# Forgetting attention: per-head stacked hi/lo value operand and softmax normalisation moved after the value product

A Trainium2 kernel in Tile, reviewed for correctness before it was run.

## The reference

~~~python
import jax, jax.numpy as jnp
from jax import lax
import numpy as np
D_MODEL = 1024
BATCH = 1
SEQ = 512
DEPTH = 2
RET_HEADS = 4
RET_DK = 128
RET_DV = 128
FOX_HEADS = 8
FOX_DH = 64
D_FF = 2816
CHUNK = 128
Q_BLOCK = 128
ROPE_BASE = 10000.0
EPS = 1e-6
RET_QK = RET_HEADS * RET_DK
RET_V = RET_HEADS * RET_DV
FOX_W = FOX_HEADS * FOX_DH
IN_SPLITS = (RET_QK, RET_QK, RET_V, RET_V, FOX_W, FOX_W, FOX_W, FOX_HEADS, D_MODEL, D_MODEL)
IN_COLS = sum(IN_SPLITS)
kernel_name = "hybrid_retention_forgetting_attention_macaron"
def rmsnorm(x, g):
    xf = x.astype(jnp.float32)
    y = xf * lax.rsqrt(jnp.mean(xf * xf, axis=-1, keepdims=True) + EPS)
    return (y * g.astype(jnp.float32)).astype(x.dtype)
def swiglu(h, w_in, w_out):
    gu = h @ w_in
    a, b = gu[..., :D_FF], gu[..., D_FF:]
    return (jax.nn.silu(a) * b) @ w_out
def split_cols(p):
    outs = []
    off = 0
    for w in IN_SPLITS:
        outs.append(p[..., off:off + w])
        off += w
    return outs
def to_heads(t, n_heads):
    b, s, _ = t.shape
    return t.reshape(b, s, n_heads, -1).transpose(0, 2, 1, 3)
def from_heads(t):
    b, h, s, d = t.shape
    return t.transpose(0, 2, 1, 3).reshape(b, s, h * d)
def rope(t):
    s, d = t.shape[2], t.shape[3]
    inv = jnp.power(ROPE_BASE, -jnp.arange(0, d, 2, dtype=jnp.float32) / d)
    ang = jnp.arange(s, dtype=jnp.float32)[:, None] * inv[None, :]
    cos, sin = jnp.cos(ang), jnp.sin(ang)
    tf = t.astype(jnp.float32)
    t1, t2 = tf[..., : d // 2], tf[..., d // 2:]
    return jnp.concatenate([t1 * cos - t2 * sin, t1 * sin + t2 * cos], axis=-1).astype(t.dtype)
def retention_chunkwise(q, k, v):
    in_dtype = v.dtype
    q = q.astype(jnp.float32)
    k = k.astype(jnp.float32) * (q.shape[-1] ** -0.5)
    v = v.astype(jnp.float32)
    b, h, s, dk = q.shape
    dv = v.shape[-1]
    n = s // CHUNK
    log_gamma = jnp.log1p(-jnp.exp2(-5.0 - jnp.arange(h, dtype=jnp.float32)))
    idx = jnp.arange(CHUNK, dtype=jnp.float32)
    diff = idx[:, None] - idx[None, :]
    decay_intra = jnp.where(diff >= 0, jnp.exp(log_gamma[:, None, None] * jnp.maximum(diff, 0.0)), 0.0)
    xi = jnp.exp(log_gamma[:, None] * (idx + 1.0))
    zeta = jnp.exp(log_gamma[:, None] * (CHUNK - 1.0 - idx))
    gamma_c = jnp.exp(log_gamma * CHUNK)
    qc = q.reshape(b, h, n, CHUNK, dk)
    kc = k.reshape(b, h, n, CHUNK, dk)
    vc = v.reshape(b, h, n, CHUNK, dv)
    scores = jnp.einsum('bhncd,bhnsd->bhncs', qc, kc) * decay_intra[None, :, None]
    inner = jnp.einsum('bhncs,bhnse->bhnce', scores, vc)
    kv = jnp.einsum('bhncd,bhnce->bhnde', kc * zeta[None, :, None, :, None], vc)
    def step(state, kv_n):
        return gamma_c[None, :, None, None] * state + kv_n, state
    _, state_prev = lax.scan(step, jnp.zeros((b, h, dk, dv), jnp.float32), jnp.moveaxis(kv, 2, 0))
    state_prev = jnp.moveaxis(state_prev, 0, 2)
    cross = jnp.einsum('bhncd,bhnde->bhnce', qc * xi[None, :, None, :, None], state_prev)
    return (inner + cross).reshape(b, h, s, dv).astype(in_dtype)
def forgetting_attention(q, k, v, log_f):
    b, h, s, d = q.shape
    c = jnp.cumsum(log_f, axis=-1)
    kpos = jnp.arange(s)
    scale = d ** -0.5
    n_blocks = s // Q_BLOCK
    def block(i):
        start = i * Q_BLOCK
        qb = lax.dynamic_slice_in_dim(q, start, Q_BLOCK, axis=2)
        cb = lax.dynamic_slice_in_dim(c, start, Q_BLOCK, axis=2)
        qpos = start + jnp.arange(Q_BLOCK)
        logits = jnp.einsum('bhqd,bhkd->bhqk', qb, k).astype(jnp.float32) * scale
        logits = logits + (cb[..., :, None] - c[..., None, :])
        logits = jnp.where(kpos[None, :] <= qpos[:, None], logits, -1e30)
        p = jax.nn.softmax(logits, axis=-1)
        return jnp.einsum('bhqk,bhkd->bhqd', p.astype(v.dtype), v)
    out = lax.map(block, jnp.arange(n_blocks))
    return jnp.moveaxis(out, 0, 2).reshape(b, h, s, d)
def mixing_sublayer(h, w_in, b_forget, ret_norm, w_o_ret, w_o_fox, w_out):
    proj = h @ w_in
    rq, rk, rv, rg, fq, fk, fv, ff, gate_r, gate_f = split_cols(proj)
    ret = retention_chunkwise(rope(to_heads(rq, RET_HEADS)), rope(to_heads(rk, RET_HEADS)), to_heads(rv, RET_HEADS))
    retf = ret.astype(jnp.float32)
    retf = retf * lax.rsqrt(jnp.mean(retf * retf, axis=-1, keepdims=True) + EPS)
    ret = from_heads(retf.astype(h.dtype)) * ret_norm
    y_ret = (jax.nn.silu(rg) * ret) @ w_o_ret
    log_f = jax.nn.log_sigmoid((ff + b_forget).astype(jnp.float32))
    fox = forgetting_attention(to_heads(fq, FOX_HEADS), to_heads(fk, FOX_HEADS), to_heads(fv, FOX_HEADS),
                               log_f.transpose(0, 2, 1))
    y_fox = from_heads(fox) @ w_o_fox
    merged = jax.nn.sigmoid(gate_r) * y_ret + jax.nn.sigmoid(gate_f) * y_fox
    return merged @ w_out
def setup_inputs(seed: int = 0) -> dict:
    key = jax.random.key(seed)
    ks = jax.random.split(key, 16)
    f32 = jnp.float32
    def nrm(k, shape, fan_in):
        return jax.random.normal(k, shape, f32) * (fan_in ** -0.5)
    def gain(k, shape):
        return 1.0 + 0.02 * jax.random.normal(k, shape, f32)
    return {
        "x": jax.random.normal(ks[0], (BATCH, SEQ, D_MODEL), f32),
        "norm_ffn1": gain(ks[1], (DEPTH, D_MODEL)),
        "w_ffn1_in": nrm(ks[2], (DEPTH, D_MODEL, 2 * D_FF), D_MODEL),
        "w_ffn1_out": nrm(ks[3], (DEPTH, D_FF, D_MODEL), D_FF),
        "norm_mix": gain(ks[4], (DEPTH, D_MODEL)),
        "w_in": nrm(ks[5], (DEPTH, D_MODEL, IN_COLS), D_MODEL),
        "b_forget": jax.random.uniform(ks[6], (DEPTH, FOX_HEADS), f32, minval=1.0, maxval=4.0),
        "ret_norm": gain(ks[7], (DEPTH, RET_V)),
        "w_o_ret": nrm(ks[8], (DEPTH, RET_V, D_MODEL), RET_V),
        "w_o_fox": nrm(ks[9], (DEPTH, FOX_W, D_MODEL), FOX_W),
        "w_out": nrm(ks[10], (DEPTH, D_MODEL, D_MODEL), D_MODEL),
        "norm_ffn2": gain(ks[11], (DEPTH, D_MODEL)),
        "w_ffn2_in": nrm(ks[12], (DEPTH, D_MODEL, 2 * D_FF), D_MODEL),
        "w_ffn2_out": nrm(ks[13], (DEPTH, D_FF, D_MODEL), D_FF),
        "norm_final": gain(ks[14], (D_MODEL,)),
    }
def reference(x, norm_ffn1, w_ffn1_in, w_ffn1_out, norm_mix, w_in, b_forget, ret_norm,
              w_o_ret, w_o_fox, w_out, norm_ffn2, w_ffn2_in, w_ffn2_out, norm_final):
    for l in range(DEPTH):
        x = x + 0.5 * swiglu(rmsnorm(x, norm_ffn1[l]), w_ffn1_in[l], w_ffn1_out[l])
        h = rmsnorm(x, norm_mix[l])
        x = x + mixing_sublayer(h, w_in[l], b_forget[l], ret_norm[l], w_o_ret[l], w_o_fox[l], w_out[l])
        x = x + 0.5 * swiglu(rmsnorm(x, norm_ffn2[l]), w_ffn2_in[l], w_ffn2_out[l])
    return rmsnorm(x, norm_final)
_drawn_inputs = setup_inputs
def setup_inputs(seed=0):
    import zlib
    import numpy as np
    out = dict(_drawn_inputs(seed))
    spreads = {}
    factors = {'norm_ffn1': 3.833,
     'norm_mix': 2.747,
     'ret_norm': 6.456,
     'norm_ffn2': 5.226,
     'norm_final': 2.872}
    for name, (base, spread) in spreads.items():
        noise = np.random.default_rng([zlib.crc32(name.encode()), seed]).standard_normal(out[name].shape)
        drawn = base * np.exp(spread * noise) if base else spread * noise
        out[name] = __import__('jax').numpy.asarray(drawn.astype(out[name].dtype))
    for name, factor in factors.items():
        out[name] = (out[name] * factor).astype(out[name].dtype)
    return out
~~~

## The kernel before

This version passed the check below.

Parts that the change does not touch are left out, as marked.

~~~python
from contextlib import ExitStack
import concourse.bass as bass
from concourse import mybir
from concourse._compat import with_exitstack
F32 = mybir.dt.float32
FR = mybir.dt.float32r
AF = mybir.ActivationFunctionType
ALU = mybir.AluOpType
AX = mybir.AxisListType
PSUM = bass.MemoryType.PSUM
DRAM = bass.MemoryType.DRAM
P = 128
T = 512
D = 1024
KD = D // P
TB = T // P
DEPTH = 2
DFF = 2816
NFF = DFF // P
FF_PARTS = (((0, 4), (4, 4)), ((8, 4), (12, 4)), ((16, 2), (18, 4)))
FF_FIRST = (((2, 4),), ((6, 4), (10, 4)), ((14, 4), (18, 4)))
FF_PAIRED = (((0, 4), (4, 2)), ((6, 4), (10, 4)), ((14, 4), (18, 4)))
RH = 4
FH = 8
FD = 64
EPS = 1e-6
NEG = -1e30
C_RQ, C_RK, C_RV, C_RG = 0, 512, 1024, 1536
C_FQ, C_FK, C_FV, C_FF = 2048, 2560, 3072, 3584
C_GR, C_GF = 3592, 4616
SLOTS = {
    "x": 8, "g": 6, "r": 3, "a": 8, "p": 3, "t": 5,
}
PAIRS = {"xh": 8, "v": 4, "o": 4, "y": 4, "qk": 4}
WB = 3
# ... lines 36 to 60 left out
):
    nc = tc.nc
    V, S, G, PE = nc.vector, nc.scalar, nc.gpsimd, nc.tensor
    const = ctx.enter_context(tc.tile_pool(name="const", bufs=1))
    wp = ctx.enter_context(tc.tile_pool(name="wp", bufs=1))
    sp = ctx.enter_context(tc.tile_pool(name="sp", bufs=1))
    tp = ctx.enter_context(tc.tile_pool(name="tp", bufs=2))
    dp = ctx.enter_context(tc.tile_pool(name="dp", bufs=2, space=DRAM))
    ps = ctx.enter_context(tc.tile_pool(name="ps", bufs=1, space=PSUM))
    def st(tag, name, dt=F32):
        return sp.tile([P, T], dt, tag=tag, bufs=SLOTS[tag], name=name)
    def st2(tag, name, dt=FR):
        return sp.tile([P, 2 * T], dt, tag=tag, bufs=PAIRS[tag], name=name)
    def hl(tag, name):
        t = st2(tag, name)
        return t[:, 0:T], t[:, T:2 * T]
    def wide(name, dt=F32):
        return sp.tile([P, 10 * P], dt, tag="wide", bufs=3, name=name)
    def small(shape, name, dt=F32, bufs=2):
        return tp.tile(shape, dt, tag=name, bufs=bufs, name=name)
    def pst(tag, bufs, name):
        return ps.tile([P, T], F32, tag=tag, bufs=bufs, name=name)
    def acc(name, other=False):
        return pst("lg", 2, name) if other else pst("acc", 3, name)
    def load(dst, src):
        nc.sync.dma_start(dst, src)
    ident = const.tile([P, P], F32, name="ident")
    load(ident, c_ident)
    NV = 6 * KD + DEPTH * 4
    gcol = const.tile([P, P], F32, name="gcol")
    ncol = const.tile([P, P], F32, name="ncol")
    ones = const.tile([P, 1], F32, name="ones")
    G.memset(ones, 1.0)
    mhalf = const.tile([P, TB], F32, name="mhalf")
    G.memset(mhalf, -0.5)
    mask = const.tile([P, P], F32, name="mask")
# ... lines 97 to 124 left out
    sqa = [None, None]
    def split(src, hi, lo, lo_eng=None):
        S.copy(hi, src)
        (lo_eng or V).tensor_tensor(out=lo, in0=src, in1=hi.bitcast(F32), op=ALU.subtract)
    def rows(w, r0, r1, c0, c1):
        return w[r0:r1, c0:c1].rearrange("(k p) c -> p k c", p=P)
    def halves(nm, dims, idx):
        n = dims[0] * dims[1]
        res = []
        for i, a in enumerate(idx):
            h = wp.tile([P, 1024], FR, tag="wH", bufs=WB, name=f"wH_{nm}{i}")
            lo = wp.tile([P, 1024], FR, tag="wL", bufs=WB, name=f"wL_{nm}{i}")
# ... lines 137 to 142 left out
    def staged(nm, parts, nk, nc_):
        w = wp.tile([P, 2048], F32, tag="wst", bufs=2, name=f"wst_{nm}")
# ... lines 145 to 148 left out
    ALL = slice(None)
# ... lines 150 to 153 left out
    def cols2(w, c, r0=0, r1=D):
        return [(ALL, ALL, rows(w, r0, r1, c, c + 2 * P))]
    def mm3(o, wh, wl, mh, ml, first, last):
        PE.matmul(o, wh, mh, start=first, stop=False)
        PE.matmul(o, wh, ml, start=False, stop=False)
        PE.matmul(o, wl, mh, start=False, stop=last)
    def proj(o, w, mvH, mvL, k0=0, nk=KD, first=True, last=True):
        h, lo = w
        for k in range(nk):
# ... lines 163 to 196 left out
    FORM_TAGS = ("y",) * 2 + ("xh",) * 8 + ("o",) * 4
    FIRST_TAGS = ("y",) * 2 + ("o",) * 4 + ("v",) * 4 + ("qk",) * 4
    tags = [None]
    def scaled(h, lo, src, g):
        S.activation(h, src, AF.Copy, scale=g)
        V.scalar_tensor_tensor(
            out=lo, in0=src, scalar=g, in1=h.bitcast(F32), op0=ALU.mult, op1=ALU.subtract
        )
    def prep_forms(n, l, k):
# ... lines 206 to 208 left out
        square(xs[k + 4], 2 * k + 1)
    def prep_blocks(n, l, k, first=False):
        if k == 0:
            tags[0] = iter(FIRST_TAGS if first else FORM_TAGS)
# ... lines 213 to 253 left out
    def to_dram(cols, n, nm):
# ... lines 255 to 258 left out
        d = dp.tile([n, P], F32, tag=f"d{n}", name=f"{nm}_d")
# ... lines 260 to 265 left out
    def flat(d):
        return d.rearrange("(o b) t -> o (b t)", o=1)
    def rstd(src, count, nm, tag="pt", bufs=2):
        o = pst(tag, bufs, f"{nm}s")
        for b in range(TB):
# ... lines 271 to 283 left out
    U_TAGS = ("g",) * 3 + ("p",) + ("a",) * 4
# ... lines 285 to 293 left out
    def wtile(w, i):
        tag = w if i % 4 else "y"
        pool, bufs = (wp, WB) if i % 4 else (sp, PAIRS["y"])
        return pool.tile([P, 1024], FR, tag=tag, bufs=bufs, name=f"{w}_{i}")
    ring = [0]
    def ffn_group(w, f, n, todo, rtok, aside):
# ... lines 300 to 305 left out
        def place(nm, tag=None):
            tag = tag or places[nm]
            nm = f"{nm}_{f}"
            if tag == "wst":
                t = wp.tile([P, 2048], F32, tag="wst", bufs=2, name=f"wst_{nm}")
# ... lines 311 to 320 left out
        def plain(ts, r, c):
            for s, t in enumerate(ts):
                load(*piece(ts, r, c, s))
            return ts
        def summed(ts, r0, c0, r1, c1):
            for s, t in enumerate(ts):
                load(*piece(ts, r0, c0, s))
# ... lines 328 to 374 left out
        Y = [acc("Y0"), pst("po", 1, "Y1")]
        step("A12", "b21", Y, True)
        X = [acc("X0"), acc("X1")]
# ... lines 378 to 381 left out
        for q in range(2):
            S.copy(c1[q], X[q][:, 0:cw])
            V.tensor_tensor(out=c1[q], in0=Y[q][:, 0:cw], in1=c1[q], op=ALU.subtract)
        more("S1", "A11", "A11")
        step("S1A11", "m2", X, False)
        for go in todo[1:]:
            go()
        d = halves_of(wide("d"))
        for q in range(2):
            S.copy(d[q], X[q][:, 0:cw])
        with tc.issue_after(last_mm[0]):
            r = rtok()
        W = [acc("W0", True), acc("W1", True)]
        step("S1", "m1", W, True)
        for q in range(2):
            S.activation(c1[q], c1[q], AF.Silu, scale=r[:, q:q + 1])
        step("S3", "m3", X, False)
        e = [st("t", f"e{q}")[:, 0:cw] for q in range(2)]
        for q in range(2):
            S.copy(e[q], X[q][:, 0:cw])
            V.tensor_tensor(out=e[q], in0=e[q], in1=W[q][:, 0:cw], op=ALU.subtract)
        more("S1A11", "A12", "A12")
        step("S1A11A12", "b22", W, False)
        for q in range(2):
            V.tensor_tensor(out=d[q], in0=W[q][:, 0:cw], in1=d[q], op=ALU.subtract)
            S.activation(d[q], d[q], AF.Silu, scale=r[:, 2 + q:3 + q])
            V.scalar_tensor_tensor(
                out=d[q], in0=e[q], scalar=r[:, 2 + q:3 + q], in1=d[q],
                op0=ALU.mult, op1=ALU.mult,
            )
        step("A22", "m4", X, False)
        for q in range(2):
            V.scalar_tensor_tensor(
# ... lines 415 to 418 left out
    def turned(ub, j, u):
        o = pst("pt", 2, "uT")
        for b in range(TB):
            PE.transpose(o[:, b * P:(b + 1) * P], ub[b][:, j * P:(j + 1) * P], ident)
        tag = U_TAGS[len(u)]
        h, lo = st(tag, "uH", FR), st(tag, "uL", FR)
        split(o, h, lo)
        u.append((h, lo))
    def ffn_in(rtok, w, groups, aside, u):
        todo = []
        ring[0] = 0
        for i, (f, n) in enumerate(groups):
            ub = ffn_group(w, f, n, todo, rtok, aside if i == 0 else None)
            todo = [
                lambda ub=ub, js=js: [turned(ub, j, u) for j in js]
# ... lines 434 to 436 left out
    def ffn_plain(w, mk):
        u, sil = [], []
        cha = mk(w, 0)
        chb = mk(w, DFF, True)
        for k in range(4):
            prep_blocks(0, 0, k, True)
        for k in range(2):
            prep_sums(0, 0, k)
        rtok = rpow(sums(), D, "x")
        R = bcast(flat(to_dram(rtok, TB, "r")), "r", "R")
        for jj in range(2):
# ... lines 448 to 452 left out
            S.activation(s, t, AF.Silu)
            sil.append(s)
        for jj in range(2):
            o = acc("pb", True)
            proj(o, chb[jj], xH, xL)
            t = st("t", "t2")
            V.tensor_tensor(out=t, in0=o, in1=R, op=ALU.mult)
            V.tensor_tensor(out=t, in0=t, in1=sil[jj], op=ALU.mult)
            h, lo = st(U_TAGS[jj], "uH", FR), st(U_TAGS[jj], "uL", FR)
            split(t, h, lo)
            u.append((h, lo))
        for k in range(2, 4):
            prep_sums(0, 0, k)
        return u, rtok
    def lazy(make):
        got = []
        def get():
            if not got:
                got.append(make())
            return got[0]
        return get
    def ffn(l, which, w_i, w_o, done, paired, first=None):
        rtok = lazy(lambda: rstd(sqa[0], D, "x"))
        parts = FF_FIRST if first else FF_PAIRED if paired else FF_PARTS
        new_places(("xh",) * 4 if first else ("v", "v", "qk", "qk"))
        for pi, groups in enumerate(parts):
            last = pi == len(parts) - 1
            u = []
            if first and pi == 0:
                u, rt = ffn_plain(w_i[l], first)
                rtok = lambda: rt
            todo = ffn_in(
                rtok, w_i[l], groups, "a" if pi == 0 and (first or which == 2) else None, u
            )
            if first and pi == 0:
# ... lines 488 to 492 left out
            for mi in range(KD // 2):
                ms = (mi, mi + 4) if last and paired else (2 * mi, 2 * mi + 1)
                os_ = [acc("po", mi % 2 == 1) for _ in range(2)]
                r0 = f0 * P
                wt = staged(f"o{which}{l}_{f0}_{mi}", [], nf, 2 * P)
                if ms[1] == ms[0] + 1:
                    load(wt, rows(w_o[l], r0, r0 + nf * P, ms[0] * P, (ms[1] + 1) * P))
                else:
                    for jj in range(2):
                        c = slice(jj * P, (jj + 1) * P)
                        load(wt[:, :, c], rows(w_o[l], r0, r0 + nf * P, ms[jj] * P, (ms[jj] + 1) * P))
                for k0, k1 in ((0, n0), (n0, nf)):
                    nk = k1 - k0
                    h, lo = (
                        wp.tile([P, 1024], FR, tag=t, bufs=WB, name=f"{t}_o")[:, 0:nk * 2 * P]
                        .rearrange("p (k c) -> p k c", k=nk) for t in ("wH", "wL")
                    )
                    split(wt[:, k0:k1], h, lo)
                    if mi == 0:
                        for go in todo[0 if k0 == 0 else 1:1 if k0 == 0 else 2]:
                            go()
                    for jj in range(2):
                        c = slice(jj * P, (jj + 1) * P)
                        if mi == 0 and k0:
                            assert len(u) == nf
                        proj(
                            os_[jj], (h[:, :, c], lo[:, :, c]),
                            [x[0] for x in u[k0:k1]], [x[1] for x in u[k0:k1]],
                            nk=nk, first=k0 == 0, last=k1 == nf,
                        )
                for jj in range(2):
                    m = ms[jj]
                    V.scalar_tensor_tensor(
                        out=xs[m], in0=os_[jj], scalar=0.5, in1=xs[m],
                        op0=ALU.mult, op1=ALU.add,
                    )
                    if last and not paired:
# ... lines 530 to 532 left out
    def ffn_last(l, w_i, w_o):
        rtok = lazy(lambda: rstd(sqa[0], D, "x"))
        new_places(("v", "v", "qk", "qk"))
        xt = [[None, None] for _ in range(TB)]
        gf = []
        def turn():
            for n in range(2):
                for b in range(TB):
                    xt[b][n] = st("x" if n else "r" if b < 3 else "p", f"xt{b}{n}")
                    o = pst("pt", 2, "xtp")
                    for m in range(4):
                        PE.transpose(
                            o[:, m * P:(m + 1) * P], xs[n * 4 + m][:, b * P:(b + 1) * P], ident
                        )
                    S.copy(xt[b][n], o)
            for n in range(2):
                g = st("x", f"gf{n}")
                load(
                    g, norm_final[n * T:(n + 1) * T].rearrange("(o d) -> o d", o=1).to_broadcast([P, T])
                )
                gf.append(g)
        def add(b, n, o, c0=0, c1=T):
            xv = xt[b][n][:, c0:c1]
            V.scalar_tensor_tensor(
                out=xv, in0=o, scalar=0.5, in1=xv, op0=ALU.mult, op1=ALU.add
            )
            return xv
        ss = [small([P, 4], f"ss{b}", bufs=1) for b in range(TB)]
        def added(b, n, o, c0=0, c1=T, col=0):
            xv = add(b, n, o[:, 0:c1 - c0], c0, c1)
            sq = st("a", "sqf")
            S.activation(sq[:, c0:c1], xv, AF.Square, accum_out=ss[b][:, col:col + 1])
            eng = G if b < TB - 1 else V
            eng.tensor_tensor(out=xv, in0=xv, in1=gf[n][:, c0:c1], op=ALU.mult)
        def finish(b, cols):
            s1 = small([P, 1], "s1")
            V.tensor_reduce(out=s1, in_=ss[b][:, 0:cols], op=ALU.add, axis=AX.X)
            r1 = rpow(s1, D, "f")
            for n in range(2):
                if n == 0:
                    S.activation(xt[b][n], xt[b][n], AF.Copy, scale=r1)
                else:
                    V.tensor_scalar(
# ... lines 576 to 578 left out
        def units(f0, nf, n):
            for k0 in range(0, nf, 4):
# ... lines 581 to 586 left out
                for i in range(0, nk, 2):
# ... lines 588 to 590 left out
                    ring[0] += 1
                    split(w[:, i:i + 2], h, lo)
                    yield k0 + i, h, lo
        for pi, groups in enumerate(FF_PARTS):
            last = pi == len(FF_PARTS) - 1
            u = []
            todo = ffn_in(rtok, w_i[l], groups, None if pi else "a", u)
            f0, nf = groups[0][0], sum(n for _, n in groups)
            def product(o, b, unit, c0=0, c1=T):
                k, h, lo = unit
                bs = slice(b * P, (b + 1) * P)
                for i in range(2):
                    uh, ul = (x[:, bs] for x in u[k + i])
                    hh, ll = h[:, i, c0:c1], lo[:, i, c0:c1]
                    PE.matmul(o, uh, hh, start=k + i == 0, stop=False)
                    PE.matmul(o, uh, ll, start=False, stop=False)
                    PE.matmul(o, ul, hh, start=False, stop=k + i == nf - 1)
            if pi == 0:
                turn()
            for n in range(2):
                if last and n == 1:
                    break
                os_ = [acc(f"po{b}", b % 2 == n) for b in range(TB)]
                for unit in units(f0, nf, n):
                    if todo:
                        todo.pop(0)()
                    for b in range(TB):
                        product(os_[b], b, unit)
                for b in range(TB):
                    if last:
                        added(b, 0, os_[b])
                    else:
                        add(b, n, os_[b])
        kept = list(units(f0, nf, 1))
        os_ = [acc(f"pz{b}", b % 2 == 1) for b in range(2)]
        for unit in kept:
            for b in range(2):
                product(os_[b], b, unit)
        for b in range(2):
            added(b, 1, os_[b], col=1)
            finish(b, 2)
        for b in range(2, TB):
            cs = ((0, T),) if b < TB - 1 else ((0, T // 2), (T // 2, T))
            for i, (c0, c1) in enumerate(cs):
                o = acc(f"pz{b}{i}", (b + i) % 2 == 1)
                for unit in kept:
                    product(o[:, 0:c1 - c0], b, unit, c0, c1)
                added(b, 1, o, c0, c1, col=1 + i)
            finish(b, 1 + len(cs))
    def mix(l):
        w = w_in[l]
        def vproj(c0, nm):
            vH, vL = [], []
            os_ = []
            def part(q):
                if q == 0:
                    os_.extend(acc(f"pv{b}", b == TB - 1) for b in range(TB))
                r0 = q * T
                n = f"{nm}{l}{q}"
                wt = staged(n, [(ALL, ALL, rows(w, r0, r0 + T, c0, c0 + T))], 4, T)
                for i, wh in enumerate(halves(n, (2, T), [wt[:, 0:2], wt[:, 2:4]])):
                    for b in range(TB):
                        proj_tok(os_[b], b, wh, q * 4 + 2 * i, 2, KD - 1, xH, xL)
                if q == 1:
                    for b in range(TB):
                        h, lo = hl("v", "v")
                        S.activation(h, os_[b], AF.Copy, scale=rtok[:, b:b + 1])
                        V.scalar_tensor_tensor(
                            out=lo, in0=os_[b], scalar=rtok[:, b:b + 1], in1=h.bitcast(F32),
                            op0=ALU.mult, op1=ALU.subtract,
                        )
                        vH.append(h)
                        vL.append(lo)
            return vH, vL, [lambda: part(0), lambda: part(1)]
        fvH, fvL, fv_units = vproj(C_FV, "fv")
        rvH, rvL, rv_units = vproj(C_RV, "rv")
        cd = dp.tile([FH, T], F32, tag="dc", name="c_d")
        def forget():
            wf = small([P, KD, FH], "wf")
            load(wf, rows(w, 0, D, C_FF, C_FF + FH))
            bf = small([FH, 1], "bf")
            load(bf, b_forget[l].rearrange("(h o) -> h o", o=1))
            ws = []
            for q in range(2):
                t = st("a", "wfs", FR)
                G.memset(t.bitcast(F32), 0.0)
                t = t.rearrange("p (k c) -> p k c", k=4)
                split(wf[:, 4 * q:4 * q + 4], t[:, :, 0:FH], t[:, :, 32:32 + FH])
                ws.append(t)
            of = pst("po", 1, "of")
            for k in range(KD):
                wk = ws[k // 4][:, k % 4]
                PE.matmul(of, wk, xH[k], start=k == 0, stop=False)
                PE.matmul(of, wk, xL[k], start=False, stop=k == KD - 1)
            z = st("t", "z")[0:FH]
            V.tensor_copy(z, of[32:32 + FH])
            V.tensor_tensor(out=z, in0=of[0:FH], in1=z, op=ALU.add)
            V.tensor_tensor(out=z, in0=z, in1=R[0:FH], op=ALU.mult)
            V.tensor_scalar(out=z, in0=z, scalar1=bf, scalar2=None, op0=ALU.add)
            lz = st("t", "lz")[0:FH]
            V.scalar_tensor_tensor(out=lz, in0=z, scalar=-1.0, in1=z, op0=ALU.mult, op1=ALU.min)
            S.activation(lz, lz, AF.Exp)
            S.activation(lz, lz, AF.Ln, bias=1.0)
            V.scalar_tensor_tensor(out=z, in0=z, scalar=0.0, in1=lz, op0=ALU.min, op1=ALU.subtract)
            one = st("a", "one")[0:FH]
            G.memset(one, 1.0)
            V.tensor_tensor_scan(lz, one, z, 0.0, ALU.mult, ALU.subtract)
            load(cd, lz)
        oH, oL = [None] * 4, [None] * 4
        qs, ks = {}, {}
        def fqk(p):
            got = []
            def fq():
                got.extend(pair(
                    f"fqk{l}{p}",
                    [(ALL, slice(0, P), rows(w, 0, D, C_FQ + p * P, C_FQ + (p + 1) * P)),
                     (ALL, slice(P, 2 * P), rows(w, 0, D, C_FK + p * P, C_FK + (p + 1) * P))],
                ))
                o = acc("pq")
                proj(o, got[0], xH, xL)
                q = st("t", "qt")
                V.scalar_tensor_tensor(
                    out=q, in0=o, scalar=FD ** -0.5, in1=R, op0=ALU.mult, op1=ALU.mult
                )
                qp = hl("qk", "q")
                for hh in range(2):
                    qq = qp[hh]
                    a, b = slice(hh * 64, hh * 64 + 64), slice(64 - hh * 64, 128 - hh * 64)
                    S.copy(qq[a], q[a])
                    G.tensor_tensor(out=qq[b], in0=q[a], in1=qq[a].bitcast(F32), op=ALU.subtract)
                    qs[2 * p + hh] = qq
            def fk():
                o = acc("pk")
                proj(o, got[1], xH, xL)
                for hh in range(2):
                    a = slice(hh * 64, hh * 64 + 64)
                    kd = st("t", f"kd{hh}")
                    for b in (slice(0, 64), slice(64, 128)):
                        V.tensor_tensor(out=kd[b], in0=o[a], in1=R[a], op=ALU.mult)
                    k1, k2 = hl("qk", f"k{hh}")
                    split(kd, k1, k2, G)
                    ks[2 * p + hh] = (k1, k2)
            return [fq, fk]
        soft, pos = {}, {}
        last_exp = []
        def probs(h, i):
            if i == 0:
                neg, diag = bcast(cd[h:h + 1], "a", f"neg{h}"), st("a", f"diag{h}")
                G.tensor_tensor(
                    out=diag.rearrange("p (b t) -> p b t", b=TB),
                    in0=neg.rearrange("p (b t) -> p b t", b=TB),
                    in1=mask.unsqueeze(1).to_broadcast([P, TB, P]), op=ALU.add,
                )
                soft[h] = (wide(f"pr{h}"), neg, diag)
            pr, neg, diag = soft[h]
            k1, k2 = ks[h]
            n = (i + 1) * P
            ts_ = slice(i * P, n)
            lg = pst("lg", 2, "lg")
            PE.matmul(lg[:, :n], qs[h][:, ts_], k1[:, :n], start=True, stop=False)
            PE.matmul(lg[:, :n], qs[h][:, ts_], k2[:, :n], start=False, stop=True)
            o0 = i * (i + 1) // 2 * P
            e = pr[:, o0:o0 + n]
            mn = small([P, 1], "mn", bufs=4)
            low = 3.0e38
            for c0, c1, add in ((0, i * P, neg), (i * P, n, diag)):
                if c1 > c0:
                    V.tensor_tensor_reduce(
                        out=e[:, c0:c1], in0=lg[:, c0:c1], in1=add[:, c0:c1], op0=ALU.add,
                        op1=ALU.min, scale=-1.0, scalar=low, accum_out=mn,
                    )
                    low = mn
            ls = small([P, 1], "ls", bufs=4)
            ins = S.activation(e, e, AF.Exp, bias=mn, scale=-1.0, accum_out=ls)
            last_exp[:] = [ins.ins]
            rl = small([P, 1], "rl", bufs=4)
            V.reciprocal(rl, ls)
            S.activation(e, e, AF.Copy, scale=rl)
        def weigh(h, j):
            p, hh = h // 2, h % 2
            pr = soft[h][0]
            n = T - j * P
            pt = pst("pt", 2, "ptr")
            for i in range(j, TB):
                o0 = (i * (i + 1) // 2 + j) * P
                PE.transpose(pt[:, (i - j) * P:(i - j + 1) * P], pr[:, o0:o0 + P], ident)
            pH, pL = st("a", "pH", FR), st("a", "pL", FR)
            split(pt[:, :n], pH[:, :n], pL[:, :n])
            if j == 0:
                pos[h] = pst("po", 1, "po")
            po = pos[h]
            vs = slice(p * P, (p + 1) * P)
            mm3(
                po[:, j * P:], fvH[j][:, vs], fvL[j][:, vs], pH[:, :n], pL[:, :n],
                j == 0, j == TB - 1,
            )
            if j == TB - 1:
                if hh == 0:
                    oH[p], oL[p] = hl("o", "o")
                r = slice(hh * 64, hh * 64 + 64)
                split(po[r], oH[p][r], oL[p][r])
        gates = {}
        def gated(o, tag, nm):
            t = st(tag, nm)
            V.tensor_tensor(out=t, in0=o, in1=R, op=ALU.mult)
            return t
        def gate(gi, m0):
            got = []
            def one(jj):
                if jj == 0:
                    c0 = (C_GR, C_GF)[gi]
                    got.extend(pair(f"g{l}{gi}{m0}", cols2(w, c0 + m0 * P)))
                o = acc("pg")
                proj(o, got[jj], xH, xL)
                gates[gi, m0 + jj] = gated(o, "g", "gt")
            return [lambda: one(0), lambda: one(1)]
        rot = []
        rqks = {}
        sgs = {}
        yH, yL = [None] * RH, [None] * RH
        def rqk(h):
            got = []
            def one(n):
                if not rot:
                    for nm, src in (("CR", c_cos), ("SR", c_sin)):
                        t = st("r", nm)
                        load(t, src)
                        G.tensor_tensor(out=t, in0=t, in1=R, op=ALU.mult)
                        rot.append(t)
                CR, SR = rot
                if n == 0:
                    got.extend(pair(
                        f"rqk{l}{h}",
                        [(ALL, slice(0, P), rows(w, 0, D, C_RQ + h * P, C_RQ + (h + 1) * P)),
                         (ALL, slice(P, 2 * P), rows(w, 0, D, C_RK + h * P, C_RK + (h + 1) * P))],
                    ))
                o = acc("prq")
                proj(o, got[n], xH, xL)
                a, bb = st("t", "ra"), st("t", "rb")
                V.tensor_tensor(out=a, in0=o, in1=CR, op=ALU.mult)
                V.tensor_tensor(out=bb[0:64], in0=o[64:128], in1=SR[64:128], op=ALU.mult)
                V.tensor_tensor(out=bb[64:128], in0=o[0:64], in1=SR[0:64], op=ALU.mult)
                G.tensor_tensor(out=a, in0=a, in1=bb, op=ALU.add)
                hi, lo = hl("qk", "rq")
                split(a, hi, lo, G)
                rqks[h, n] = (hi, lo)
            return [lambda: one(0), lambda: one(1)]
# ... lines 838 to 847 left out
        def retain(h):
            env = {}
            def score(j):
                if j == 0:
                    for hn in (h, h + 1):
                        if hn < RH and hn not in decs:
                            decs[hn] = st("a", "dec")
                            load(decs[hn], c_decay[:, hn])
                    env["ro"] = pst("po", 1, "ro")
                (qH, qL), (kH, kL) = rqks[h, 0], rqks[h, 1]
                js = slice(j * P, (j + 1) * P)
                n = T - j * P
                sc = pst("lg", 2, "sc")
                mm3(sc[:, :n], kH[:, js], kL[:, js], qH[:, j * P:], qL[:, j * P:], True, True)
                s = st("a", "s")
                V.tensor_tensor(out=s[:, :n], in0=sc[:, :n], in1=decs[h][:, :n], op=ALU.mult)
                sH, sL = st("a", "sH", FR), st("a", "sL", FR)
                split(s[:, :n], sH[:, :n], sL[:, :n], G)
                es = slice(h * P, (h + 1) * P)
                mm3(
                    env["ro"][:, j * P:], rvH[j][:, es], rvL[j][:, es], sH[:, :n], sL[:, :n],
                    j == 0, j == TB - 1,
                )
            def post():
                osb = st("p", "osb")
                S.copy(osb, env["ro"])
                sq = st("p", "rsq")
                S.activation(sq, osb, AF.Square)
                rb = bcast(flat(to_dram(rstd(sq, P, "h", "pt", 2), TB, "rr")), "p", "rb")
                V.scalar_tensor_tensor(
                    out=osb, in0=osb, scalar=rgain(l, h), in1=rb, op0=ALU.mult, op1=ALU.mult
                )
                sg = sgs[h]
                S.activation(sg, sg, AF.Silu)
                G.tensor_tensor(out=osb, in0=osb, in1=sg, op=ALU.mult)
                yH[h], yL[h] = hl("y", "y")
                split(osb, yH[h], yL[h], G)
            return [lambda j=j: score(j) for j in range(TB)] + [post]
        def interleave(main, fill):
            done = 0
            for i, f in enumerate(main):
                f()
                upto = (i + 1) * len(fill) // len(main)
# ... lines 891 to 893 left out
        def step(h):
            res = []
            for i in range(TB):
                if h < FH:
                    res.append(lambda i=i: probs(h, i))
                if h > 0:
                    res.append(lambda i=i: weigh(h - 1, i))
            return res
        rv_units[0]()
        with tc.issue_after(last_mm[0]):
            rtok = rstd(sqa[0], D, "x")
            R = bcast(flat(to_dram(rtok, TB, "r")), "r", "R")
        for f in rv_units[1:] + rqk(0):
# ... lines 907 to 910 left out
        interleave(retain(2), rqk(3))
        interleave(retain(3), fv_units)
        for f in fqk(0):
            f()
# ... lines 915 to 919 left out
        def m_pair(m):
            return hl("v" if m < 4 else "qk", f"m{m}")
        for m in range(0, KD, 2):
            for gi in range(2):
# ... lines 924 to 926 left out
            ch = pair(
                f"wo{l}{m}",
                [(slice(0, 4), ALL, rows(w_o_ret[l], 0, 4 * P, m * P, (m + 2) * P)),
                 (slice(4, 8), ALL, rows(w_o_fox[l], 0, 4 * P, m * P, (m + 2) * P))],
            )
            for jj in range(2):
                g0, g1 = gates[0, m + jj], gates[1, m + jj]
                with tc.issue_after(last_exp[0]):
                    S.activation(g0, g0, AF.Sigmoid)
                    S.activation(g1, g1, AF.Sigmoid)
                o2 = acc("pyr", True)
                proj(o2, ch[jj], yH, yL, nk=4)
                V.tensor_tensor(out=g0, in0=o2, in1=g0, op=ALU.mult)
                o1 = acc("pyf", True)
                proj(o1, ch[jj], oH, oL, k0=4, nk=4)
                V.tensor_tensor(out=g1, in0=o1, in1=g1, op=ALU.mult)
                G.tensor_tensor(out=g0, in0=g0, in1=g1, op=ALU.add)
                hi, lo = m_pair(m + jj)
                split(g0, hi, lo, G)
                mH.append(hi)
                mL.append(lo)
        for k in range(KD // 2):
            ch = pair(f"wo2{l}{k}", [
                (ALL, slice(jj * P, (jj + 1) * P),
                 rows(w_out[l], 0, D, (k + 4 * jj) * P, (k + 4 * jj + 1) * P))
                for jj in range(2)
            ])
            for jj in range(2):
                m = k + 4 * jj
                o = acc("pw", k % 2 == 1)
                proj(o, ch[jj], mH, mL)
                V.tensor_tensor(out=xs[m], in0=o, in1=xs[m], op=ALU.add)
            prep_forms(2, l, k)
    ssx = const.tile([P, 2 * TB], F32, name="ssx")
    def sums():
        o = small([P, TB], "sumx")
        V.tensor_tensor(out=o, in0=ssx[:, 0:TB], in1=ssx[:, TB:2 * TB], op=ALU.add)
        return o
    def first_pair(w, c0, aside=False):
# ... lines 966 to 968 left out
        else:
            t = wp.tile([P, 2048], F32, tag="wst", bufs=2, name="wst_first")
            t = t.rearrange("p (k c) -> p k c", k=KD)
            ts = [t[:, k:k + n] for k in range(0, KD, n)]
        for i, t in enumerate(ts):
            load(t, rows(w, i * n * P, (i + 1) * n * P, c0, c0 + 2 * P))
        res = []
        for jj in range(2):
            res.append([
                wp.tile([P, 1024], FR, tag=tag, bufs=WB, name=f"{tag}_first")
                .rearrange("p (k c) -> p k c", k=KD) for tag in ("wH", "wL")
            ])
        for jj in range(2):
            for i, t in enumerate(ts):
                split(
                    t[:, :, jj * P:(jj + 1) * P],
                    *(x[:, i * n:(i + 1) * n] for x in res[jj]),
                )
        return res
    def inputs():
        for hf in range(2):
            xi = []
            for b in range(TB):
                t = st("g", "xi")
                load(t, x[0, b * P:(b + 1) * P, hf * T:(hf + 1) * T])
                xi.append(t)
            if hf == 0:
                gains(0, DEPTH * KD, ((0, norm_ffn1),))
            for m in range(hf * 4, hf * 4 + 4):
                o = pst("pt", 2, "xT") if m % 2 else pst("lg", 2, "xT")
                for b in range(TB):
                    PE.transpose(o[:, b * P:(b + 1) * P], xi[b][:, (m % 4) * P:(m % 4 + 1) * P], ident)
                if m % 2:
                    S.copy(xs[m], o)
                else:
                    V.tensor_copy(xs[m], o)
                xH[m], xL[m] = hl("xh", f"xh{m}")
                scaled(xH[m], xL[m], xs[m], gain(0, 0, m))
            for b in range(TB):
                sq = st("r", "sq")
                c = hf * TB + b
                S.activation(sq, xi[b], AF.Square, accum_out=ssx[:, c:c + 1])
    inputs()
    for l in range(DEPTH):
        ffn(l, 1, w_ffn1_in, w_ffn1_out, lambda m: prep(1, l, m), False, None if l else first_pair)
        mix(l)
        if l + 1 < DEPTH:
            ffn(l, 2, w_ffn2_in, w_ffn2_out, lambda k: prep_forms(0, l + 1, k), True)
        else:
            ffn_last(l, w_ffn2_in, w_ffn2_out)
# ... lines 1019 to 1038 left out
_INS = [
# ... lines 1040 to 1042 left out
_CONSTS = ["c_cos", "c_sin", "c_decay", "c_mask", "c_ident"]
def kernel(**inputs):
# ... lines 1045 to 1048 left out
    nc = bacc.Bacc(
        "TRN2", target_bir_lowering=False, num_devices=1, dynamic_dma_scratch_size=2048
    )
    tables = _tables()
    arrays, args = {}, []
    for name in _INS + _CONSTS:
        a = np.ascontiguousarray(inputs[name] if name in inputs else tables[name])
        arrays[f"in_{name}"] = a
        args.append(
            nc.dram_tensor(f"in_{name}", a.shape, mybir.dt.from_np(a.dtype), kind="ExternalInput").ap()
        )
    o = nc.dram_tensor("out_0", (1, T, D), F32, kind="ExternalOutput").ap()
# ... lines 1061 to 1065 left out
~~~

## The change

The value projection of the forgetting attention now stores, for each head, 64 high columns followed by 64 low columns, so one 128-column stationary operand carries both halves. Each key block then takes two matmuls in place of three, and the two 64-row halves of the result are added when PSUM is read out. The probabilities stay unnormalised. The row sums of a head pair are collected in one tile, inverted once, spread and transposed on the tensor engine, and multiplied into the pair's output.

~~~diff
--- before.py
+++ after.py
@@ -638,9 +638,9 @@
                 added(b, 1, o, c0, c1, col=1 + i)
             finish(b, 1 + len(cs))
     def mix(l):
         w = w_in[l]
-        def vproj(c0, nm):
+        def vproj(c0, nm, stacked=False):
             vH, vL = [], []
             os_ = []
             def part(q):
                 if q == 0:
@@ -653,17 +653,27 @@
                         proj_tok(os_[b], b, wh, q * 4 + 2 * i, 2, KD - 1, xH, xL)
                 if q == 1:
                     for b in range(TB):
                         h, lo = hl("v", "v")
+                        if stacked:
+                            for g, t in enumerate((h, lo)):
+                                t = t.rearrange("p (h s d) -> p h s d", h=4, s=2)
+                                scaled(
+                                    t[:, :, 0], t[:, :, 1],
+                                    os_[b][:, g * 256:(g + 1) * 256]
+                                    .rearrange("p (h d) -> p h d", h=4), rtok[:, b:b + 1],
+                                )
+                            vH.append((h, lo))
+                            continue
                         S.activation(h, os_[b], AF.Copy, scale=rtok[:, b:b + 1])
                         V.scalar_tensor_tensor(
                             out=lo, in0=os_[b], scalar=rtok[:, b:b + 1], in1=h.bitcast(F32),
                             op0=ALU.mult, op1=ALU.subtract,
                         )
                         vH.append(h)
                         vL.append(lo)
             return vH, vL, [lambda: part(0), lambda: part(1)]
-        fvH, fvL, fv_units = vproj(C_FV, "fv")
+        fvS, _, fv_units = vproj(C_FV, "fv", True)
         rvH, rvL, rv_units = vproj(C_RV, "rv")
         cd = dp.tile([FH, T], F32, tag="dc", name="c_d")
         def forget():
             wf = small([P, KD, FH], "wf")
@@ -730,12 +740,14 @@
                     k1, k2 = hl("qk", f"k{hh}")
                     split(kd, k1, k2, G)
                     ks[2 * p + hh] = (k1, k2)
             return [fq, fk]
-        soft, pos = {}, {}
+        soft, pos, sums_of, osbs = {}, {}, {}, {}
         last_exp = []
         def probs(h, i):
             if i == 0:
+                if h % 2 == 0:
+                    sums_of[h // 2] = small([P, 2 * TB], "ls")
                 neg, diag = bcast(cd[h:h + 1], "a", f"neg{h}"), st("a", f"diag{h}")
                 G.tensor_tensor(
                     out=diag.rearrange("p (b t) -> p b t", b=TB),
                     in0=neg.rearrange("p (b t) -> p b t", b=TB),
@@ -759,14 +771,27 @@
                         out=e[:, c0:c1], in0=lg[:, c0:c1], in1=add[:, c0:c1], op0=ALU.add,
                         op1=ALU.min, scale=-1.0, scalar=low, accum_out=mn,
                     )
                     low = mn
-            ls = small([P, 1], "ls", bufs=4)
-            ins = S.activation(e, e, AF.Exp, bias=mn, scale=-1.0, accum_out=ls)
+            c = 2 * i + h % 2
+            ins = S.activation(
+                e, e, AF.Exp, bias=mn, scale=-1.0, accum_out=sums_of[h // 2][:, c:c + 1]
+            )
             last_exp[:] = [ins.ins]
-            rl = small([P, 1], "rl", bufs=4)
-            V.reciprocal(rl, ls)
-            S.activation(e, e, AF.Copy, scale=rl)
+        def normed(p):
+            rl = small([P, 2 * TB], "rl")
+            V.reciprocal(rl, sums_of[p])
+            rw = st("p", "rw")
+            V.tensor_copy(
+                rw.rearrange("p (c d) -> p c d", d=FD), rl.unsqueeze(2).to_broadcast([P, 2 * TB, FD])
+            )
+            rb = pst("pt", 2, "rlT")
+            for i in range(TB):
+                PE.transpose(rb[:, i * P:(i + 1) * P], rw[:, i * P:(i + 1) * P], ident)
+            osb = osbs[p]
+            V.tensor_tensor(out=osb, in0=rb, in1=osb, op=ALU.mult)
+            oH[p], oL[p] = hl("o", "o")
+            split(osb, oH[p], oL[p])
         def weigh(h, j):
             p, hh = h // 2, h % 2
             pr = soft[h][0]
             n = T - j * P
@@ -778,18 +803,20 @@
             split(pt[:, :n], pH[:, :n], pL[:, :n])
             if j == 0:
                 pos[h] = pst("po", 1, "po")
             po = pos[h]
-            vs = slice(p * P, (p + 1) * P)
-            mm3(
-                po[:, j * P:], fvH[j][:, vs], fvL[j][:, vs], pH[:, :n], pL[:, :n],
-                j == 0, j == TB - 1,
-            )
+            v = fvS[j][h // 4][:, (h % 4) * P:(h % 4 + 1) * P]
+            PE.matmul(po[:, j * P:], v, pH[:, :n], start=j == 0, stop=False)
+            PE.matmul(po[:, j * P:], v, pL[:, :n], start=False, stop=j == TB - 1)
             if j == TB - 1:
                 if hh == 0:
-                    oH[p], oL[p] = hl("o", "o")
+                    osbs[p] = st("p", "osum")
                 r = slice(hh * 64, hh * 64 + 64)
-                split(po[r], oH[p][r], oL[p][r])
+                o = osbs[p][r]
+                S.copy(o, po[64 - hh * 64:128 - hh * 64])
+                V.tensor_tensor(out=o, in0=po[r], in1=o, op=ALU.add)
+                if hh == 1:
+                    normed(p)
         gates = {}
         def gated(o, tag, nm):
             t = st(tag, nm)
             V.tensor_tensor(out=t, in0=o, in1=R, op=ALU.mult)
~~~

## The check

The check is the build for the chip, then a run in the instruction-level simulator with its race detector on. The run must end, and the outputs must be finite and agree with the reference within bounds. The ways it can end:

A. it passes
B. a data race: two accesses to the same memory (SBUF, PSUM or DRAM) that nothing orders, a PSUM bank conflict among them
C. a semaphore race: a wait that different increments can meet, or an increment or clear that is not ordered with a wait and can change what the wait sees
D. deadlock or hang: instructions wait on each other for ever, whether the build finds the cycle, the simulator stops, or the run times out
E. NaN or inf turns up in an output or on the way
F. wrong values: finite, but they differ from the reference by more than the check allows
G. a read of memory that was never written or still holds another tile's data, or an access out of bounds
H. the build refuses the kernel: no space, an operand or instruction that the hardware rules do not allow, or a check of the builder such as low-precision accumulation
I. the chip stops the program with an error

## The review, before the run

**Stacked layout.** In `vproj`, each 512-wide half is viewed as `"p (h s d) -> p h s d", h=4, s=2`, which gives d = 64. Half g takes source columns g\*256 to g\*256+255, which are heads 4g to 4g+3. `weigh` reads `fvS[j][h // 4][:, (h % 4) * P:(h % 4 + 1) * P]`, so head h gets its 64 hi columns and then its 64 lo columns. `t` is rebound but `h, lo` are not, so `vH.append((h, lo))` keeps the flat views. Both the s=0 and s=1 planes are written, so all 512 columns are initialised. Both writers output float32r, as before.

**Product and fold.** Rows 0:64 of `po` hold hi·(pH+pL) and rows 64:128 hold lo·(pH+pL). For hh=0, `S.copy` moves rows 64:128 into rows 0:64 and V adds `po[0:64]`. For hh=1 the halves swap, and the sum lands in rows 64:128. Either way the result is hi+lo in the rows that `w_o_fox` expects. V has one PSUM and one SBUF input, both starting at partition `r`. The read shifted by 64 partitions starts at a legal quadrant, and `rqk` already makes the same shift on V.

**Accumulation.** The first matmul at j=0 starts the group over all 512 columns and 128 partitions. Every later one has `start=False`, and only the pL matmul of j=3 stops. `po` has one bank. The next head's j=0 waits for the two reads of this head.

**Row sums.** Column `c = 2 * i + h % 2` takes each of 0..7 exactly once over four blocks and two heads, so `V.reciprocal` reads no unwritten column. `accum_out` overwrites its target, as its use on the never-cleared `ssx` shows.

**Transposed normaliser.** `rw[q, c*64+d] = rl[q, c]`. Block i covers c = 2i and 2i+1, so after the transpose rows 0:64 carry the even head and rows 64:128 the odd head, at token i\*128+q. This matches `osb`.

**Slots.**
- `ls` has two buffers. `sums_of[p+1]` is first written in step 2p+2, while `sums_of[p]` is read by `normed(p)` at the end of that step. `sums_of[p+2]` comes two steps later, so two buffers suffice.
- Tag `p` has three slots. At most `osum` and `rw` of one pair are live together. The next `osum` is first written in step 2p+3, after `normed(p)`. The retention `post` calls that use `p` come earlier, the last of them inside `interleave(retain(3), fv_units)`.
- Tag `o` has four pairs for four head pairs. They are only first written later than before.
- `pt` has two banks and `rlT` is one more tile in that rotation. PSUM still totals 2+3+1+2 = 8 banks.
- SBUF shrinks by 128 bytes a partition, because `ls` and `rl` go from four [P,1] tiles, each padded to 32 bytes, to two [P,8] tiles each.

**PSUM banks across engines.** With `stacked`, the ScalarE read for g=1 is independent of the VectorE read for g=0, and both touch bank `os_[b]`. The Trainium skill, "PSUM — Partial Sum Buffer", says that even two reads from different engines collide there. The kernel adds no order of its own. It relies on Tile ordering any two accesses to one bank of one tile, which Tile does. In the fold, V needs `o` from `S.copy`, so those two reads are ordered by data.

**Numerics.** `exp(mn - e)` lies in [0, 1] with a maximum of 1, so the row sum is at least 1 and its reciprocal is finite. Scaling after the product is algebraically the same. The split keeps the same relative precision, and the lo·pL term that was dropped before is now included. Masked entries still give 0.

**Operand rules.** `unsqueeze(2).to_broadcast` mirrors the existing use on `mask`. `bitcast(F32)` on a strided view already occurs in `forget`. The split of `osb` reads two SBUF operands that both start at partition 0.

**Least trusted place.** This is the stacked evacuation in `vproj`: strided outputs, and two engines reading one bank with only the framework ordering them.

Chances: A 89%, B 2%, C 1%, D 2%, E 1%, F 2%, G 1%, H 2%, I 0%.

Forecast: A

## The result

The version passed the check. It also gave the right result on a Trainium2 chip.

## Which parts matter

Each of these was run through the same check:

- the change without its part at lines 657 to 657 (from `S.activation(h, os_[b], AF.Copy, scale=rtok[:, b:b + 1])`) of the kernel before: was refused by the build ("IndexError: too many indices for AP: access pattern is 1-dimensional, but 2 were indexed /   line 932, in mix: interleave(step(0) + step(1), fqk(1)) /   line 906, in interleave: f()")

## Why

The version passes because each part of the changed path keeps one layout, one slot order and one accumulation group from its writer to its reader.

**Stacked values.** `t.rearrange("p (h s d) -> p h s d", h=4, s=2)` on 512 columns gives d = 64. Plane s=0 receives the hi part and s=1 the lo part, so each head owns 128 adjacent columns. `fvS[j][h // 4][:, (h % 4) * P:(h % 4 + 1) * P]` selects exactly those.

The run without the stacked block ties these lines together. There `vH.append(h)` stores a plain access pattern. `[h // 4]` then takes one partition of it, and the second index is refused: "access pattern is 1-dimensional, but 2 were indexed". That run stops at the build, so it says nothing about values. A rearrange ordered `(s h d)` would build and give wrong numbers (not run).

**Accumulation.** The pH matmul has `start=j == 0` and the pL matmul `start=False`. The first one covers all 128 partitions and 512 columns, and everything later adds. The Trainium skill, "PSUM — Partial Sum Buffer", says such a first matmul clears the written bits of the whole bank. With `start=j == 0` on the pL matmul as well, the pH product of j=0 would be overwritten on the chip (not run).

**Fold.** `S.copy(o, po[64 - hh * 64:128 - hh * 64])` fetches the half that is not `r`, and the add takes `po[r]`. For hh=0 that is 64:128 onto 0:64. For hh=1 it is 0:64 onto 64:128. The add reads `o`, so the two PSUM reads are ordered by data. The next head's `po` shares the single buffer and must wait for both reads.

**Normaliser.** `c = 2 * i + h % 2` fills columns 0..7 once each over four blocks and two heads. `rw` spreads each column over 64 places, so transposed block i has the even head in rows 0:64 and the odd head in rows 64:128, the layout of `osb`. Numbering the columns `TB * (h % 2) + i` would still fill all eight but pair the wrong sums with the rows (not run). The row sum is at least 1, since the largest `exp(mn - e)` is 1, so `V.reciprocal` stays finite.

**Slots.** `weigh(2p+1, TB-1)` runs in `step(2p+2)` and calls `normed(p)`. `sums_of[p+1]` is first written earlier in that same step, so two `ls` tiles are live at once and `bufs=2` holds them. With one buffer, the new tile's first write would wait for a read that stands later in code order (not run). Tag `p` holds `osum` and `rw` in three slots.

**Shared bank in `vproj`.** The ScalarE read for g=1 has no data relation to the VectorE read for g=0, yet both touch `os_[b]`. Only the framework's ordering of same-bank accesses within a tile separates them. Raw code without a semaphore there would be exposed to a bank conflict.

The evidence does not settle the error margin or whether the change is faster. No other part was removed on its own, so the remaining points rest on reading the code together with the pass.

## On a chip

The version also gave the right result on a Trainium2 chip, so the shifted ScalarE copy, the strided writes and the fp32 transposes hold there in that run. The Trainium skill, "PSUM — Partial Sum Buffer", says colliding reads can return wrong data near the edge of the overlap even when no error is raised. One right run is therefore weaker evidence for the order of the `os_[b]` reads than the ordering itself.

## The review in hindsight

The forecast was right. The deciding step was following one head's columns from the rearrange in `vproj` through `weigh` and the fold to the transposed sums, with real indices. Counting when `normed(p)` falls relative to the first writes of `sums_of[p+1]` and the next `osum` closed the slot question for `ls` and `p`.

One support was weaker than it looked. The review justified the 64-partition shift with "`rqk` already makes the same shift on V", but in the change the shift is made by `S.copy` on ScalarE. None of the lines shown in the kernel before makes a shifted copy on that engine. The statement that the read starts at a legal quadrant was the real argument, and the run confirms it.

The place named as least trusted, the two engines reading `os_[b]`, was a fair choice. The removed-part run touches the same block but concerns only its shape.

## What to carry to other kernels

When an operand's layout changes, trace one index from the writer's rearrange to the reader's slice. The run with the stacked block left out was refused because the second index did not fit the rank of what was stored, and a permuted layout of the same rank would give no such warning. When a per-row scaling is moved past a product, check that every column of the collected sums is written once and that their order after the transpose matches the rows they scale. When one evacuation becomes several from the same PSUM bank on two engines, find what orders the reads that share no data, because reads against reads also collide.
